# A change to a kernel

A Trainium2 kernel in Tile. Each change is traced through the code before it is run; then its result is given, and at the end why.

## The inputs

From the reference program:

~~~python
D_MODEL = 2048
BATCH = 1
SEQ = 256
DEPTH = 1
EPS = 1e-6
BRANCH_WIDTH = 1024
N_BRANCH = 3
A_HEADS = 8
A_KEY = 128
A_VAL = BRANCH_WIDTH // A_HEADS
A_FDIM = A_HEADS * A_KEY
A_CHUNK = 64
B_HEADS = 8
B_HDIM = BRANCH_WIDTH // B_HEADS
B_CONV = 4
B_C = 8.0
C_HDIM = 64
C_HEADS = BRANCH_WIDTH // C_HDIM
C_GROUPS = 2
C_STATE = 128
C_CONV = 4
C_CHUNK = 128
C_CONV_DIM = BRANCH_WIDTH + 2 * C_GROUPS * C_STATE
SPLITS = (A_FDIM, A_FDIM, BRANCH_WIDTH, BRANCH_WIDTH, BRANCH_WIDTH, BRANCH_WIDTH, BRANCH_WIDTH, C_CONV_DIM, C_HEADS, N_BRANCH * D_MODEL)
IN_COLS = sum(SPLITS)
kernel_name = 'hybrid_hgrn2_rglru_ssd_gated_merge'
_first_inputs = setup_inputs
_narrow_inputs = setup_inputs
~~~

The reference program's inputs, by name, type and shape:

~~~text
x: float32 [1, 256, 2048]
norm_w: float32 [1, 2048]
w_in: float32 [1, 2048, 14864]
hgrn_lb_logits: float32 [1, 1024]
hgrn_norm_w: float32 [1, 1024]
rglru_conv_w: float32 [1, 4, 1024]
rglru_conv_b: float32 [1, 1024]
rglru_wa: float32 [1, 8, 128, 128]
rglru_ba: float32 [1, 8, 128]
rglru_wx: float32 [1, 8, 128, 128]
rglru_bx: float32 [1, 8, 128]
rglru_lambda: float32 [1, 1024]
ssd_conv_w: float32 [1, 4, 1536]
ssd_conv_b: float32 [1, 1536]
ssd_dt_bias: float32 [1, 16]
ssd_a_log: float32 [1, 16]
ssd_d: float32 [1, 16]
ssd_norm_w: float32 [1, 1024]
w_out: float32 [1, 3072, 2048]
final_norm_w: float32 [2048]
~~~

## The kernel

This version passes the check below. Parts that the changes do not touch are left out, as marked.

~~~python
from contextlib import ExitStack
import numpy as np
import concourse.bass as bass
import concourse.tile as tile
from concourse import mybir
from concourse._compat import with_exitstack
F32 = mybir.dt.float32
F32R = mybir.dt.float32r
U8 = mybir.dt.uint8
AF = mybir.ActivationFunctionType
ALU = mybir.AluOpType
P = 128
D = 2048
S = 256
KD = D // P
BW = 1024
EPS = 1e-6
NEG = -1e30
LEVELS = (64, 32, 16, 8, 4, 2)
A_Q, A_F, A_I, A_Z = 0, 1024, 2048, 3072
B_X, B_Z = 4096, 5120
C_Z, C_X, C_DT, GATES = 6144, 7168, 8704, 8720
C_B = C_X + 1024
C_C = C_X + 1280
def plan():
    out = []
    def c(name, *spans):
        out.append((name, "C", spans))
    def t(name, col):
        out.append((name, "T", col))
    def merge(n, cb):
        t(f"gate{n}_{cb}", GATES + n * D + cb * 512)
        out.append((f"wout{n}_{cb}", "O", (n, cb)))
    for g in range(2):
        bc = ((C_B + g * P, P), (C_C + g * P, P))
# ... lines 36 to 56 left out
PLAN = plan()
NT = {"C": 2, "CC": 4, "T": 4, "O": 2}
FIRST = {}
_n = 0
for _name, _kind, _ in PLAN:
    FIRST[_name] = _n
    _n += NT[_kind]
NTILES = _n
LASTH = 2 * NTILES - 4
PC = {}
# ... lines 67 to 71 left out
NPC = _n
CC = {"ident": (0, 128), "cbm": (128, 384), "scan2": (512, 256), "scan": (128, 512)}
EARLY, LATE, NCC = 768, 128, 768
SETS = {AF.Exp: ("exp_and_others", "natural_log_exp_and_others"), AF.Ln: ("natural_log_exp_and_others",), AF.Tanh: ("exp_and_others",),
        AF.Sqrt: ("sqrt_and_others",)}
class Clock:
    LAT = {"pe": 0.25, "act": 0.25, "dve": 0.2, "pool": 0.3}
    def __init__(self):
        self.t = {"pe": 0.0, "act": 0.0, "dve": 0.0, "pool": 0.0}
        self.after, self.end = 0.0, 0.0
        self.stall = 0.0
    def run(self, e, c, after=None):
        s = max(self.t[e], self.after if after is None else after)
        self.t[e] = s + c
        self.end = max(self.end, s + c + self.LAT[e])
        return s + c + self.LAT[e]
class Engine:
    def __init__(self, eng, kind, clock):
        self.eng, self.kind, self.clock = eng, kind, clock
        self.set = None
    def tables(self, func):
        want = SETS.get(func)
        if want and self.set not in want:
            self.set = want[0]
            self.eng.preload_act_table_set(self.set)
            self.clock.run("act", 1.3)
    def cost(self, name, n, k):
        if self.kind == "pe":
            return max(4 * n, 4 * k["lhsT"].shape[-1]) / 2400 if name == "matmul" else 0.11
        if self.kind == "pool":
            return 0.1 + n * (0.00225 if name == "tensor_tensor" else 0.00107)
        if self.kind == "act":
            return 0.12 + n / 1200 + (0.09 if hasattr(k.get("bias"), "shape") or hasattr(k.get("scale"), "shape") else 0)
        if name in ("tensor_scalar", "tensor_copy"):
            return 0.13 + n / 1600
        if name == "reciprocal":
            return 0.1 + n / 158
        return 0.13 + n / 960
    def __getattr__(self, name):
        f = getattr(self.eng, name)
        def call(*a, **k):
            o = k["out"] if "out" in k else a[0]
            n = 1
            for x in o.shape[1:]:
                n *= x
            if self.kind == "act":
                self.tables(k.get("func"))
            self.clock.run(self.kind, self.cost(name, n, k))
            return f(*a, **k)
        return call
class Stream:
    def __init__(self, gen):
        self.gen, self.t, self.needs = gen, 0.0, ""
class Streams:
    NAMES = {"p": "pe", "a": "act", "v": "dve", "g": "pool"}
    def __init__(self, clock, caps):
        self.clock = clock
        self.free = {k: [0.0] * n for k, n in caps.items()}
        self.list, self.pending = [], []
        self.cur = None
        self.ready = lambda: True
    def add(self, gen, t=0.0):
        s = Stream(gen)
        s.t = max(t, self.clock.t["pe"])
        self.list.append(s)
    def get(self, name, needs):
        while not self.free[name]:
            yield ""
        self.cur.t = max(self.cur.t, self.free[name].pop(0))
        yield needs
    def take(self, name):
        self.force(lambda: self.free[name])
        return self.free[name].pop(0)
    def put(self, name):
        self.free[name].append(max(self.clock.end, self.clock.after))
    def step(self, s):
        c = self.clock
        c.after, c.end, self.cur = s.t, 0.0, s
        try:
            s.needs = next(s.gen)
            s.t = max(s.t, c.end)
        except StopIteration:
            self.list.remove(s)
        self.cur = None
        c.after, c.end = 0.0, 0.0
    def fits(self, s):
        t = self.clock.t
        for n in s.needs:
            e = self.NAMES[n]
            if e == "pe":
                if s.t + MARGIN > t["pe"]:
                    return False
            elif s.t > max(t[e], t["pe"]) + TOL or t[e] > t["pe"] + HEAD:
                return False
        return True
    def turn(self):
        n = 0
        for s in list(self.list):
            if self.fits(s):
                was = s.needs
                self.step(s)
                n += was != "" or s.needs != ""
        return n
    def flush(self):
        if self.pending and self.ready():
            self.pending.pop(0)()
    def quantum(self):
        self.flush()
        for _ in range(8):
            if not self.turn():
                break
    def force(self, cond):
        n = 0
        while not cond():
            n += 1
            assert n < 5000, "the streams wait for each other"
            self.flush()
            if not self.turn():
                for s in self.list:
                    if s.needs:
                        t0 = self.clock.t["pe"]
                        self.step(s)
                        self.clock.stall += max(0.0, self.clock.t["pe"] - t0)
                        break
MARGIN = 0.3
TOL = 0.3
HEAD = 4.0
WB = 4
RB = 3
TRACE = True
@with_exitstack
def trunk(ctx, tc, xT, xtok, w, wdt, wax, prm, heads, cst, msk, fnw, out):
    nc = tc.nc
    PSUM = bass.MemoryType.PSUM
    consts = ctx.enter_context(tc.tile_pool(name="consts", bufs=1))
    big = ctx.enter_context(tc.tile_pool(name="big", bufs=1))
    wpool = ctx.enter_context(tc.tile_pool(name="wpool", bufs=WB))
    bop = ctx.enter_context(tc.tile_pool(name="bop", bufs=2))
    gpool = ctx.enter_context(tc.tile_pool(name="gpool", bufs=2))
    pp = ctx.enter_context(tc.tile_pool(name="pp", bufs=2, space=PSUM))
    pm = ctx.enter_context(tc.tile_pool(name="pm", bufs=4, space=PSUM))
    ET = mybir.EngineType
    ctx.enter_context(tc.manual_schedule(engines={ET.PE, ET.Activation, ET.DVE, ET.Pool, ET.SP}))
    ck = Clock()
    act, dve, mm = Engine(nc.scalar, "act", ck), Engine(nc.vector, "dve", ck), Engine(nc.tensor, "pe", ck)
    gpe = Engine(nc.gpsimd, "pool", ck)
    gp, pe = nc.gpsimd, nc.tensor
    st = Streams(ck, {"pm": 1, "cpad": 2, "conv": 1, "gz": 2, "yg": 1, "bc": 1, "f": 2, "q": 2, "A1": 1, "A2": 1, "ls": 1, "lk": 2, "b1": 0, "brd": 2})
    pr = consts.tile([P, NPC], F32, name="pr")
    nc.scalar.dma_start(out=pr, in_=prm)
    act.tables(AF.Ln)
    eps = consts.tile([P, 1], F32, name="eps")
    gp.memset(eps, EPS)
    ones = consts.tile([P, P], F32, name="ones")
    gp.memset(ones, 1.0)
    xc_t = big.tile([P, KD, S], F32, tag="x16", name="xc_t")
    cs = consts.tile([P, NCC], F32, name="cs")
    hp = consts.tile([16, 2], F32, name="hp")
    mk = consts.tile([P, 6, P], U8, name="mk")
    def cc(name):
        o, n = CC[name]
        return cs[:, o:o + n]
    def pc(name, i=0, n=1):
        o = PC[name][0] + i
        return pr[:, o:o + n]
    scwh = consts.tile([P, 60], F32, name="scwh")
    snwh = consts.tile([P, 8], F32, name="snwh")
    hnwh = consts.tile([P, 8], F32, name="hnwh")
    nba = consts.tile([P, 8], F32, name="nba")
    bxh = consts.tile([P, 8], F32, name="bxh")
    dve.tensor_scalar(out=scwh, in0=pr[:, PC["scw"][0]:PC["scw"][0] + 60], scalar1=0.5, scalar2=None, op0=ALU.mult)
    dve.tensor_scalar(out=snwh, in0=pc("snw", 0, 8), scalar1=0.5, scalar2=None, op0=ALU.mult)
    dve.tensor_scalar(out=hnwh, in0=pc("hnw", 0, 8), scalar1=-0.5, scalar2=None, op0=ALU.mult)
    dve.tensor_scalar(out=nba, in0=pc("ba", 0, 8), scalar1=-1.0, scalar2=None, op0=ALU.mult)
    dve.tensor_scalar(out=bxh, in0=pc("bx", 0, 8), scalar1=0.5, scalar2=None, op0=ALU.mult)
    ident = cc("ident")
    def flat(t):
        return t.rearrange("p a b -> p (a b)")
    flags = {}
    def flag(name):
        flags[name] = max(ck.end, ck.after)
    def flagged(name):
        while name not in flags:
            yield ""
        st.cur.t = max(st.cur.t, flags[name])
    raws, parts, there, done = {}, {}, {}, {}
    dma = [2.0]
    def load(t, after):
        if t < NTILES:
            raws[t] = wpool.tile([P, 2048], F32, name="raw", bufs=RB)
            nc.sync.dma_start(out=raws[t], in_=w[t])
            dma[0] = max(dma[0], after + 1.5) + 2.9
            there[2 * t] = there[2 * t + 1] = dma[0] + 0.5
    m1cm, m2cm = tc.tile_pool(name="cb1", bufs=1), tc.tile_pool(name="cb2", bufs=2)
    m1, m2 = m1cm.__enter__(), m2cm.__enter__()
    wd = m1.tile([P, KD * 16], F32, tag="btg", name="wd")
    x_there = []
    def first_loads(t, c0, c1):
        nc.sync.dma_start(out=raws[t][:, c0:c1], in_=w[t][:, c0:c1])
        dma[0] += 1.46 * (c1 - c0) / 1024
    def first_x(k0, k1):
        nc.sync.dma_start(out=xc_t[:, k0:k1], in_=xT[:, k0:k1])
        dma[0] += 1.46 * (k1 - k0) / 4
    for q in range(RB):
        raws[q] = wpool.tile([P, 2048], F32, name="raw", bufs=RB)
# ... lines 277 to 292 left out
    def split(h):
# ... lines 294 to 298 left out
        if h < LASTH:
            hi = wpool.tile([P, 1024], F32R, name="whi")
            lo = wpool.tile([P, 1024], F32R, name="wlo")
            ck.after = max(there[h], done.get(h - WB, 0.0))
        else:
            hi = fin["pool"].tile([P, 1024], F32R, name="whj", bufs=4)
            lo = fin["pool"].tile([P, 1024], F32R, name="wlj", bufs=4)
# ... lines 306 to 311 left out
        ck.after = ck.end = 0.0
        if h % 2:
            del raws[h // 2]
            load(h // 2 + RB, t)
            if h // 2 == 1:
                nc.sync.dma_start(out=cs[:, :EARLY], in_=cst[:, :EARLY])
                nc.sync.dma_start(out=hp, in_=heads)
                nc.sync.dma_start(out=wd, in_=wdt)
    def first_split(u):
        if u == 0:
            parts[0] = [wpool.tile([P, 1024], F32R, name=n) for n in ("whi", "wlo")]
            split_done.add(0)
        hi, lo = parts[0][:2]
        sl = slice(u * 512, u * 512 + 512)
        nc.scalar.copy(out=hi[:, sl], in_=raws[0][:, sl])
        t = ck.run("act", 0.54, there[-1 - u])
        nc.vector.tensor_tensor(out=lo[:, sl], in0=raws[0][:, sl], in1=hi[:, sl].bitcast(F32), op=ALU.subtract)
        t = ck.run("dve", 0.6, t)
        parts[0] = (hi, lo, t)
    hT = big.tile([P, KD, 2, S], F32R, name="hT")
    vt = big.tile([P, 2, BW], F32, name="vt")
    def part(h):
        split(h + WB - 1)
        hi, lo, t = parts.pop(h)
        ck.stall += max(0.0, t - ck.t["pe"])
        ck.t["pe"] = max(t, ck.t["pe"])
        return hi, lo
    def spent(h, last):
        ck.t["pe"] += 0.64
        if last:
            done[h] = ck.t["pe"] + 0.25
        st.quantum()
    def chan_block(name):
        h0 = 2 * FIRST[name]
        ps = pp.tile([P, 2, 512], F32, name="ps")
        for q in range(4):
            hi, lo = part(h0 + q)
            for kk in range(4):
                k = q * 4 + kk
                for ct in range(2):
                    c0 = kk * 256 + ct * 128
                    pe.matmul(ps[:, ct], lhsT=hi[:, c0:c0 + 128], rhs=flat(hT[:, k]), start=k == 0, stop=False)
                    pe.matmul(ps[:, ct, S:], lhsT=lo[:, c0:c0 + 128], rhs=hT[:, k, 0], start=False, stop=k == KD - 1)
                spent(h0 + q, kk == 3)
        return ps
    def first_quarter(ps, q, hi, lo, h):
        passes = [(k, ct, i, j) for k in range(4) for ct in range(2) for i, j in ((0, 0), (0, 1), (1, 0))]
        if h < 2:
            passes.sort(key=lambda p: (p[0] // 2 if h == 0 else 0, p[2] + p[2] + p[3]))
        last = len(passes) - 1
        for n, (kk, ct, i, j) in enumerate(passes):
            c0 = kk * 256 + ct * 128
            pe.matmul(ps[:, ct], lhsT=(hi, lo)[i][:, c0:c0 + 128], rhs=hT[:, q * 4 + kk, j], start=q == 0 and n == 0, stop=q == 3 and n == last)
            if n % 6 == 5:
                spent(h, n == last)
    def chan_pair():
        both = pp.tile([P, 2, 512], F32, name="ps")
# ... lines 369 to 387 left out
    def tok_block(name, hi_ap, lo_ap, nk):
        h0 = 2 * FIRST[name]
        both = pp.tile([P, 2, 512], F32, name="ps")
# ... lines 391 to 402 left out
    def last_block(hi_ap, lo_ap, then):
        ws = []
        for j, c0, c1 in ((0, 0, 512), (1, 0, 256), (1, 256, 512)):
            ps = pp.tile([P, 2, 512], F32, name="ps")[:, 0]
            o = ps[:, c0:c1]
            for k in range(8):
                if j == 0 and k % 2 == 0:
                    ws.append(part(LASTH + k // 2))
                hi, lo = ws[k // 2]
                sl = slice((k % 2) * 512 + c0, (k % 2) * 512 + c1)
                pe.matmul(o, lhsT=hi_ap(k, j), rhs=hi[:, sl], start=k == 0, stop=False)
                pe.matmul(o, lhsT=hi_ap(k, j), rhs=lo[:, sl], start=False, stop=False)
                pe.matmul(o, lhsT=lo_ap(k, j), rhs=hi[:, sl], start=False, stop=k == 7)
                if j == 0:
                    spent(LASTH + k // 2, False)
            then(ps, j, c0, c1)
    def h_hi(k, j):
        return hT[:, k, 0, j * P:(j + 1) * P]
    def h_lo(k, j):
        return hT[:, k, 1, j * P:(j + 1) * P]
    rstd = consts.tile([P, 1, S], F32, name="rstd")
    rtok = consts.tile([P, 2, 2], F32, name="rtok")
    ssum = m1.tile([P, S], F32, tag="yg", name="ssum")
    rv = m1.tile([P, 2, S], F32, tag="br", name="rv")
    st.ready = lambda: "rstd" in flags
    def chunk(q):
        x = xc_t[:, 4 * q:4 * q + 4]
        hi, lo = hT[:, 4 * q:4 * q + 4, 0], hT[:, 4 * q:4 * q + 4, 1]
        ck.after = x_there[q + 1]
        y = bop.tile([P, 2, S], F32, name="boh")
        for kk in range(2):
            act.activation(out=hi[:, kk], in_=x[:, kk], func=AF.Copy, scale=pc("norm_w", 4 * q + kk))
            dve.tensor_scalar(out=y[:, kk], in0=x[:, 2 + kk], scalar1=pc("norm_w", 4 * q + 2 + kk), scalar2=None, op0=ALU.mult)
        ck.after = ck.end
        act.copy(out=hi[:, 2:4], in_=y)
        for kk in range(2):
            low(4 * q + kk)
        ck.after = ck.end
        dve.tensor_tensor(out=lo[:, 2:4], in0=y, in1=hi[:, 2:4].bitcast(F32), op=ALU.subtract)
        xs_at[q] = ck.end
        ck.after = ck.end = 0.0
    def low(k):
        dve.scalar_tensor_tensor(out=hT[:, k, 1], in0=xc_t[:, k], scalar=pc("norm_w", k), in1=hT[:, k, 0].bitcast(F32), op0=ALU.mult, op1=ALU.subtract)
    def first_chunk(u):
        ck.after = x_there[u]
        for k in (2 * u, 2 * u + 1):
            act.activation(out=hT[:, k, 0], in_=xc_t[:, k], func=AF.Copy, scale=pc("norm_w", k))
        for k in (2 * u, 2 * u + 1):
            low(k)
        xs_at[0] = ck.end - 1.5
        ck.after = ck.end = 0.0
    def squares(q):
        x = xc_t[:, 4 * q:4 * q + 4]
        sq = bop.tile([P, 4, S], F32, name="bol")
        act.activation(out=sq, in_=x, func=AF.Square)
        ck.after = ck.end
        gpe.tensor_tensor(out=sq[:, 0:2], in0=sq[:, 0:2], in1=sq[:, 2:4], op=ALU.add)
        if q == 0:
            gpe.tensor_tensor(out=ssum, in0=sq[:, 0], in1=sq[:, 1], op=ALU.add)
        else:
            gpe.tensor_tensor(out=sq[:, 0], in0=sq[:, 0], in1=sq[:, 1], op=ALU.add)
            gpe.tensor_tensor(out=ssum, in0=ssum, in1=sq[:, 0], op=ALU.add)
        ck.after = ck.end = 0.0
    xs_at = {}
    def norm_stream():
        yield from st.get("pm", "p")
        ms = pm.tile([P, 512], F32, name="pmt")
        mm.matmul(ms[:, :S], lhsT=ones, rhs=ssum, start=True, stop=True)
        for j in range(2):
            mm.matmul(ms[:, S + j:S + j + 1], lhsT=ssum[:, j * P:(j + 1) * P], rhs=ones[:, 0:1], start=True, stop=True)
        yield "av"
        r0, v = rv[:, 0], rv[:, 1]
        act.activation(out=r0, in_=ms[:, :S], func=AF.Ln, scale=1.0 / D, bias=eps)
        act.activation(out=r0, in_=r0, func=AF.Exp, scale=-0.5)
        yield "v"
        dve.scalar_tensor_tensor(out=v, in0=ms[:, :S], scalar=D * EPS, in1=r0, op0=ALU.add, op1=ALU.mult)
        dve.tensor_scalar(out=rtok[:, 0], in0=ms[:, S:S + 2], scalar1=1.0 / D, scalar2=EPS, op0=ALU.mult, op1=ALU.add)
        st.put("pm")
        dve.scalar_tensor_tensor(out=v, in0=v, scalar=-0.5 / D, in1=r0, op0=ALU.mult, op1=ALU.mult)
        dve.scalar_tensor_tensor(out=rstd[:, 0], in0=v, scalar=1.5, in1=r0, op0=ALU.add, op1=ALU.mult)
        flag("rstd")
        half = m1.tile([P, 2], F32, name="half")
        gp.memset(half, -0.5)
        gp.tensor_tensor(out=rtok[:, 0], in0=rtok[:, 0], in1=half, op=ALU.pow)
        gp.tensor_scalar(out=rtok[:, 1], in0=rtok[:, 0], scalar1=0.5, scalar2=None, op0=ALU.mult)
        flag("rtok")
    rcoef = consts.tile([P, 8], F32, name="rcoef")
    lt = consts.tile([P, 8], F32, name="lt")
    lsm = consts.tile([P, 8], F32, name="lsm")
    lbv = consts.tile([P, 8], F32, name="lbv")
    lnlb = consts.tile([P, 8], F32, name="lnlb")
    ln1lb = consts.tile([P, 8], F32, name="ln1lb")
    nlnlb = consts.tile([P, 8], F32, name="nlnlb")
    def param_stream():
        yield "a"
        act.activation(out=lt, in_=pc("lam", 0, 8), func=AF.Abs)
        act.activation(out=lt, in_=lt, func=AF.Exp, scale=-1.0)
        act.activation(out=lt, in_=lt, func=AF.Ln, bias=1.0)
        yield "v"
        dve.tensor_scalar(out=rcoef, in0=pc("lam", 0, 8), scalar1=-1.0, scalar2=0.0, op0=ALU.mult, op1=ALU.max)
        dve.tensor_tensor(out=rcoef, in0=rcoef, in1=lt, op=ALU.add)
        dve.tensor_scalar(out=rcoef, in0=rcoef, scalar1=-8.0, scalar2=None, op0=ALU.mult)
        dve.tensor_tensor(out=lsm, in0=pc("lbl", 0, 8), in1=pc("lbl", 0, 8), op=ALU.subtract)
        yield "a"
# ... lines 507 to 510 left out
        dve.tensor_tensor(out=lbv, in0=lsm, in1=lsm, op=ALU.subtract)
        dve.tensor_scalar(out=lnlb, in0=lbv, scalar1=2.0 ** -60, scalar2=None, op0=ALU.max)
        yield "a"
        act.activation(out=lnlb, in_=lnlb, func=AF.Ln)
        act.activation(out=ln1lb, in_=lbv, func=AF.Ln, scale=-1.0, bias=1.0)
        yield "v"
        dve.tensor_scalar(out=lbv, in0=lbv, scalar1=0.0, scalar2=NEG, op0=ALU.is_le, op1=ALU.mult)
        dve.tensor_tensor(out=lnlb, in0=lnlb, in1=lbv, op=ALU.add)
        dve.tensor_scalar(out=nlnlb, in0=lnlb, scalar1=-1.0, scalar2=None, op0=ALU.mult)
        flag("params")
    bo, left = {}, {2: 2, 1: 4, 0: 4}
    ready = {}
    def branch_out(n):
        bo[n] = (bop.tile([P, 8, S], F32R, name="boh"), bop.tile([P, 8, S], F32R, name="bol"))
    def split_branch(n, i, cnt, f):
        h, l = bo[n]
        yield "a"
        act.copy(out=h[:, i:i + cnt], in_=f)
        yield "v"
        dve.tensor_tensor(out=l[:, i:i + cnt], in0=f, in1=h[:, i:i + cnt].bitcast(F32), op=ALU.subtract)
        left[n] -= 1
    def until(name):
        while name not in ready:
            yield ""
        t, when = ready.pop(name)
        st.cur.t = max(st.cur.t, when)
        return t
    def evacuated(name, t):
        ready[name] = (t, ck.end)
        ck.after = ck.end = 0.0
    def joined(o, ps):
        act.copy(out=o, in_=ps[:, :, S:])
        ck.after = ck.end
        dve.tensor_tensor(out=o, in0=o, in1=ps[:, :, 0:S], op=ALU.add)
        dve.tensor_tensor(out=o, in0=o, in1=rstd.broadcast_to([P, 2, S]), op=ALU.mult)
    def silu2(pool, ps, name):
        ck.after = max(st.take("gz"), ck.t["pe"] - 0.4)
        t = pool.tile([P, 2, S], F32, name="gz", bufs=2)
        joined(t, ps)
        th = ps[:, :, 0:S]
        ck.after = ck.end
        act.activation(out=th, in_=t, func=AF.Tanh, scale=0.5)
        ck.after = ck.end
        dve.scalar_tensor_tensor(out=t, in0=th, scalar=1.0, in1=t, op0=ALU.add, op1=ALU.mult)
        evacuated(name, t)
    def padded(pool, ps, name):
        ck.after = max(st.take("cpad"), ck.t["pe"] - 0.4)
        t = pool.tile([P, 2, S + 3], F32, name="cpad", bufs=2)
        gp.memset(t[:, :, 0:3], 0.0)
        if name in ("c_bc0", "c_x00"):
            dve.tensor_tensor(out=t[:, :, 3:], in0=ps, in1=rstd.broadcast_to([P, 2, S]), op=ALU.mult)
        else:
            joined(t[:, :, 3:], ps)
        evacuated(name, t)
    def conv(o, xp, wt, wis, bs, step):
        yield "v"
        for j in range(4):
            for ct in range(2):
                wj = wt[:, wis[ct] + j * step:wis[ct] + j * step + 1]
                xj = xp[:, ct, j:j + S]
                if j == 0:
                    dve.tensor_scalar(out=o[:, ct], in0=xj, scalar1=wj, scalar2=bs[ct], op0=ALU.mult, op1=ALU.add)
                else:
                    dve.scalar_tensor_tensor(out=o[:, ct], in0=xj, scalar=wj, in1=o[:, ct], op0=ALU.mult, op1=ALU.add)
            if j in (1, 2):
                yield "v"
    dt = m1.tile([P, 2, 16], F32, name="dt")
    cum = m1.tile([P, 3, 16], F32, name="cum")
    dram = ctx.enter_context(tc.tile_pool(name="dram", bufs=1, space=bass.MemoryType.DRAM))
    sums = dram.tile([16, S], F32, name="sums")
    wdd = m1.tile([P, KD, 3, 16], F32R, tag="csq", name="wdd")
    def dt_stream():
# ... lines 583 to 589 left out
        dtp = pm.tile([P, 512], F32, name="pmt")
# ... lines 591 to 595 left out
        dtr = m1.tile([16, S], F32, tag="ba_", name="dtr")
        d1 = m1.tile([16, S], F32, tag="br", name="d1")
        rows = m1.tile([16, 2, S], F32, tag="wx", name="rows")
        nea = m1.tile([16, 1], F32, name="nea")
# ... lines 600 to 612 left out
        off = m1.tile([16, 2, 8], F32, name="off")
        gp.memset(off, 0.0)
        run = m1.tile([16, S], F32, tag="btg", name="run")
# ... lines 616 to 621 left out
        gp.dma_start(out=sums, in_=rows[:, 0])
# ... lines 623 to 631 left out
    def conv_silu(pool, name, tag, tiles):
        xp = yield from until(name)
        yield from st.get("conv", "v")
        u = pool.tile([P, 2, S], F32, name=tag)
        th = m1.tile([P, 2, S], F32, name="cth")
# ... lines 637 to 645 left out
    def brd_stream():
        yield from flagged("rows")
        for n in range(4):
            yield from st.get("brd", "")
            t = m2.tile([P, 4, S], F32, name="brd")
            gp.dma_start(out=t, in_=sums[4 * n:4 * n + 4].unsqueeze(0).broadcast_to([P, 4, S]))
            ready[f"brd{n}"] = (t, st.cur.t + (8.0 if n < 1 else 5.0))
    def c_group(g):
# ... lines 654 to 656 left out
        cbp = pm.tile([P, 512], F32, name="pmt")
        mm.matmul(cbp[:, 0:256], lhsT=bc[:, 0, 0:P], rhs=bc[:, 1], start=True, stop=True)
        mm.matmul(cbp[:, 256:384], lhsT=bc[:, 0, P:S], rhs=bc[:, 1, P:S], start=True, stop=True)
        st.put("bc")
        yield "v"
        cbT = m2.tile([P, 384], F32, name="cbT")
        dve.tensor_tensor(out=cbT, in0=cbp[:, 0:384], in1=cc("cbm"), op=ALU.mult)
        st.put("pm")
        cbTs[g] = cbT
        yield from st.get("yg", "")
        ygs[g] = m1.tile([P, 4, S], F32, name="yg")
# ... lines 668 to 670 left out
        sq = m1.tile([P, 4, S], F32, name="csq")
# ... lines 672 to 675 left out
        dve.tensor_tensor(out=sq[:, 0], in0=sq[:, 0], in1=sq[:, 1], op=ALU.add)
        yield from st.get("pm", "p")
        msq = pm.tile([P, 512], F32, name="pmt")
        mm.matmul(msq[:, :S], lhsT=ones, rhs=sq[:, 0], start=True, stop=True)
        yield "a"
        rs = m1.tile([P, S], F32, name="crs")
        act.activation(out=rs, in_=msq[:, :S], func=AF.Ln, scale=1.0 / 2048, bias=eps)
        act.activation(out=rs, in_=rs, func=AF.Exp, scale=-0.5)
        yield "v"
        rv = m1.tile([P, S], F32, tag="csq", name="rv")
        dve.scalar_tensor_tensor(out=rv, in0=msq[:, :S], scalar=2048 * EPS, in1=rs, op0=ALU.add, op1=ALU.mult)
        st.put("pm")
        dve.scalar_tensor_tensor(out=rv, in0=rv, scalar=-0.5 / 2048, in1=rs, op0=ALU.mult, op1=ALU.mult)
        dve.scalar_tensor_tensor(out=rs, in0=rv, scalar=1.5, in1=rs, op0=ALU.add, op1=ALU.mult)
# ... lines 690 to 698 left out
    def c_unit(g, i):
# ... lines 700 to 703 left out
        yield from flagged("dt")
        yield from st.get("pm", "p")
        xtp = pm.tile([P, 2, 4, 64], F32, name="pmt")
        for j in range(2):
            for ct in range(2):
                mm.transpose(xtp[:, j, 2 * ct:2 * ct + 2], xs[:, ct, j * P:(j + 1) * P], identity=ident)
        def decays(ct):
            e = m2.tile([P, 2, 3, P], F32, name="ce")
            for hh in range(2):
                h = h0 + 2 * ct + hh
                for r, j in ((0, 0), (2, 1)):
                    dve.tensor_scalar(out=e[:, hh, r], in0=brd[:, 2 * ct + hh, j * P:(j + 1) * P], scalar1=cum[:, r, h:h + 1], scalar2=0.0, op0=ALU.add, op1=ALU.max)
                act.activation(out=e[:, hh, 1], in_=brd[:, 2 * ct + hh, P:S], func=AF.Exp, scale=-1.0, bias=cum[:, 1, h:h + 1])
            return e
        yield "va"
        xdt = m1.tile([P, 2, 4, 64], F32, name="xdt")
        dve.tensor_tensor(out=xdt, in0=xtp, in1=dt[:, :, h0:h0 + 4].unsqueeze(3).broadcast_to([P, 2, 4, 64]), op=ALU.mult)
        e0 = decays(0)
        yield "av"
        act.activation(out=e0[:, :, 0::2], in_=e0[:, :, 0::2], func=AF.Exp, scale=-1.0)
        e1 = decays(1)
        yield "av"
        yp = pm.tile([P, 2, S], F32, name="pmt")
# ... lines 727 to 729 left out
        dve.tensor_tensor(out=e0, in0=e0, in1=cb2, op=ALU.mult)
        act.activation(out=ev, in_=ev, func=AF.Exp, scale=-1.0)
        yield "pv"
        def outputs(ct, e):
            for hh in range(2):
                o = yp[hh * 64:(hh + 1) * 64, ct]
                mm.matmul(o, lhsT=xdt[:, 0, 2 * ct + hh], rhs=e[:, hh, 0:256], start=True, stop=False)
                mm.matmul(o[:, P:S], lhsT=xdt[:, 1, 2 * ct + hh], rhs=e[:, hh, 256:384], start=False, stop=True)
        outputs(0, e0)
        dve.tensor_tensor(out=e1, in0=e1, in1=cb2, op=ALU.mult)
# ... lines 740 to 743 left out
        for ct in range(2):
            ti = g * 4 + i * 2 + ct
            dve.scalar_tensor_tensor(out=yg[:, 2 * i + ct], in0=xs[:, ct], scalar=pc("sd", ti), in1=yp[:, ct], op0=ALU.mult, op1=ALU.add)
        st.put("pm")
        gz = yield from until(f"c_z{g}{i}")
        yield "v"
        dve.tensor_tensor(out=yg[:, 2 * i:2 * i + 2], in0=yg[:, 2 * i:2 * i + 2], in1=gz, op=ALU.mult)
        st.put("gz")
    def b_unit(i):
# ... lines 753 to 755 left out
        wx = m1.tile([P, 2, 2, P], F32, name="wx")
        gp.dma_start(out=wx, in_=wax[:, i])
        xc = m1.tile([P, 2, S], F32, tag="yg", name="bxc")
        yield from conv(xc, xp, pr, [PC["rcw"][0] + 2 * i + ct for ct in range(2)], [pc("rcb", 2 * i + ct) for ct in range(2)], 8)
        st.put("cpad")
        yield from st.get("pm", "p")
        rps = pm.tile([P, 2, S], F32, name="pmt")
        ips = pm.tile([P, 2, S], F32, name="pmt")
        r = m1.tile([P, 2, S], F32, name="br")
        tg = m1.tile([P, 2, S], F32, name="btg")
        a = m1.tile([P, 2, S], F32, name="ba_")
        th = m1.tile([P, 2, S], F32, tag="cth", name="bth")
        for ct in range(2):
            mm.matmul(rps[:, ct], lhsT=wx[:, ct, 0], rhs=xc[:, ct], start=True, stop=True)
        yield "pa"
        for ct in range(2):
            mm.matmul(ips[:, ct], lhsT=wx[:, ct, 1], rhs=xc[:, ct], start=True, stop=True)
        for ct in range(2):
            h = 2 * i + ct
            act.activation(out=r[:, ct], in_=rps[:, ct], func=AF.Exp, scale=-1.0, bias=nba[:, h:h + 1])
        yield "av"
        dve.tensor_scalar(out=r, in0=r, scalar1=1.0, scalar2=None, op0=ALU.add)
        for ct in range(2):
            h = 2 * i + ct
            act.activation(out=tg[:, ct], in_=ips[:, ct], func=AF.Tanh, scale=0.5, bias=bxh[:, h:h + 1])
        st.put("pm")
        for q in range(4):
            yield "v"
# ... lines 784 to 786 left out
        for ct in range(2):
            h = 2 * i + ct
            act.activation(out=a[:, ct], in_=r[:, ct], func=AF.Exp, scale=rcoef[:, h:h + 1])
            act.activation(out=th[:, ct], in_=r[:, ct], func=AF.Tanh, scale=rcoef[:, h:h + 1])
        act.activation(out=r, in_=a, func=AF.Square)
        yield "v"
        dve.scalar_tensor_tensor(out=r, in0=r, scalar=1.0, in1=th, op0=ALU.add, op1=ALU.mult)
        yield "a"
        act.activation(out=r, in_=r, func=AF.Sqrt, scale=-1.0)
        yield "v"
        dve.memset(a[:, 1, 0:1], 0.0)
        dve.scalar_tensor_tensor(out=tg, in0=r, scalar=0.25, in1=tg, op0=ALU.mult, op1=ALU.mult)
        hs = m1.tile([P, 2, S], F32, tag="xdt", name="bh")
# ... lines 800 to 806 left out
    A = {}
    def open_a():
        a1cm, a2cm = tc.tile_pool(name="a1", bufs=1), tc.tile_pool(name="a2", bufs=2)
        A["cms"] = (a2cm, a1cm)
        A[1], A[2] = a1cm.__enter__(), a2cm.__enter__()
        A["kl"] = [A[1].tile([P, 256 if n < 2 else 512], F32, name=f"kl{L}") for n, L in enumerate(LEVELS)]
        A["k0"] = A[1].tile([P, 512], F32, name="k0")
        gp.dma_start(out=cs[:, LATE:LATE + 512], in_=cst[:, EARLY:])
        mkf = A[1].tile([P, 6, P], F32, tag="ql", name="mkf")
        gp.dma_start(out=mkf, in_=msk)
        for t in A["kl"][2:]:
            gp.memset(t, 0.0)
        gp.tensor_copy(out=mk, in_=mkf)
    def halves(t, L):
        v = t.rearrange("p (n two l) -> p n two l", two=2, l=L)
        return v[:, :, 0], v[:, :, 1]
    def a_unit(i):
# ... lines 824 to 827 left out
        l1 = a1.tile([P, 512], F32, name="l1")
        lk = a2.tile([P, 512], F32, name="lk")
        act.activation(out=l1, in_=f, func=AF.Abs)
        act.activation(out=l1, in_=l1, func=AF.Exp, scale=-1.0)
        act.activation(out=l1, in_=l1, func=AF.Ln, bias=1.0)
        yield from st.get("ls", "v")
        ls = a1.tile([P, 512], F32, name="ls")
        dve.scalar_tensor_tensor(out=ls, in0=f, scalar=0.0, in1=l1, op0=ALU.min, op1=ALU.subtract)
        hs = [(2 * i + ct, slice(ct * S, ct * S + S)) for ct in range(2)]
        for h, sl in hs:
            dve.tensor_scalar(out=ls[:, sl], in0=ls[:, sl], scalar1=ln1lb[:, h:h + 1], scalar2=None, op0=ALU.add)
        yield "v"
        dve.tensor_scalar(out=f, in0=f, scalar1=-1.0, scalar2=0.0, op0=ALU.mult, op1=ALU.min)
# ... lines 841 to 843 left out
        for h, sl in hs:
            act.activation(out=f[:, sl], in_=ls[:, sl], func=AF.Abs, bias=nlnlb[:, h:h + 1])
        act.activation(out=f, in_=f, func=AF.Exp, scale=-1.0)
        act.activation(out=f, in_=f, func=AF.Ln, bias=1.0)
        yield "v"
# ... lines 849 to 853 left out
        b = a1.tile([P, 512], F32, name="b")
        c = a1.tile([P, 512], F32, name="c")
        fo = a1.tile([P, 256], F32, name="fo")
# ... lines 857 to 860 left out
        ql = a1.tile([P, 7, 256], F32, name="ql")
        for n, L in enumerate(LEVELS):
            yield "v"
            c0, _ = halves(c, L)
            b0, b1 = halves(b, L)
            kd = kl[n].rearrange("p (n l) -> p n l", l=L) if n < 2 else halves(kl[n], L)[0]
            ref = b0[:, :, L - 1:L].broadcast_to([P, 256 // L, L])
            ka = a2.tile([P, 256], F32, name="ka")
            kav = ka.rearrange("p (n l) -> p n l", l=L)
            dve.tensor_tensor(out=kav, in0=c0, in1=ref, op=ALU.add)
            qv = ql[:, n].rearrange("p (n l) -> p n l", l=L)
            if L != 64:
# ... lines 873 to 879 left out
        rx = a1.tile([P, 2, 2], F32, name="rx")
        dve.tensor_tensor(out=rx[:, :, 0:1], in0=b4[:, :, 0, 63:64], in1=b4[:, :, 1, 63:64], op=ALU.add)
        dve.tensor_copy(out=rx[:, :, 1:2], in_=b4[:, :, 1, 63:64])
        kx = a1.tile([P, 2, 2, 64], F32, name="kx")
# ... lines 884 to 901 left out
        dve.tensor_tensor(out=q4[:, :, P:], in0=q4[:, :, 1:P:2], in1=fo.rearrange("p (w l) -> p w l", w=4), op=ALU.mult)
        yield from st.get("pm", "p")
        op = pm.tile([P, 2, S], F32, name="pmt")
        for ct in range(2):
            h = 2 * i + ct
            p1 = pm.tile([P, 4, 2, 64], F32, name="pmt")
            p2 = pm.tile([P, 512], F32, name="pmt")
            p3 = pm.tile([P, 2, 192], F32, name="pmt")
            p2v = p2[:, 0:256].rearrange("p (n j u) -> p n j u", n=2, j=2)
            px = p2[:, 256:384]
            for j in range(2):
                ts = slice(ct * S + j * P, ct * S + (j + 1) * P)
                mm.matmul(p3[:, j], lhsT=k0[:, ts], rhs=q[:, ct, j], start=True, stop=True)
            for n in (4, 5, 2, 3, 0, 1):
                for j in range(2):
                    t0 = ct * S + j * P
                    qs = ql[:, n, ct * P + j * 64:ct * P + (j + 1) * 64]
                    if n > 1:
                        mm.matmul(p1[:, n, j] if n < 4 else p2v[:, n - 4, j], lhsT=kl[n][:, t0:t0 + P], rhs=qs, start=True, stop=True)
                    elif n == 0:
                        mm.matmul(p1[0:64, n, j], lhsT=kl[n][:, ct * P + j * 64:ct * P + (j + 1) * 64], rhs=qs, start=True, stop=True)
                    else:
                        for u in (0, 1):
                            mm.matmul(p1[64 * u:64 * u + 32, n, j, 32 * u:32 * u + 32], lhsT=kl[n][:, ct * P + j * 64 + 32 * u:ct * P + j * 64 + 32 * u + 32], rhs=qs[:, 32 * u:32 * u + 32], start=True, stop=True)
                if n in (5, 3):
                    yield "p"
            mm.matmul(px, lhsT=flat(kx[:, ct]), rhs=ql[:, 6, ct * P:(ct + 1) * P], start=True, stop=True)
            yield "va"
            sc = a2.tile([P, 3, P], F32, name="sc")
# ... lines 931 to 945 left out
            hv = slice(h * P, h * P + P)
            mm.matmul(op[:, ct], lhsT=vt[:, 0, hv], rhs=flat(sc[:, 0:2]), start=True, stop=False)
            mm.matmul(op[:, ct, P:S], lhsT=vt[:, 1, hv], rhs=sc[:, 2], start=False, stop=True)
            if ct == 0:
                yield "p"
        st.put("q")
        yield "a"
        osq = a1.tile([P, 512], F32, tag="b", name="osq")
        act.activation(out=osq, in_=flat(op), func=AF.Square)
        yield "p"
        om = pm.tile([P, 512], F32, name="pmt")
        mm.matmul(om, lhsT=ones, rhs=osq, start=True, stop=True)
        yield "a"
        act.activation(out=osq, in_=om, func=AF.Ln, scale=1.0 / P, bias=eps)
        act.activation(out=osq, in_=osq, func=AF.Exp, scale=-0.5)
        rq = a1.tile([P, 512], F32, tag="c", name="rq")
        act.activation(out=rq, in_=osq, func=AF.Square, scale=(0.5 / P) ** 0.5)
        yield "v"
        gz = yield from until(f"a_z{i}")
        of = a1.tile([P, 2, S], F32, tag="ql", name="of")
        dve.scalar_tensor_tensor(out=rq, in0=om, scalar=P * EPS, in1=rq, op0=ALU.add, op1=ALU.mult)
        for ct in range(2):
            h = 2 * i + ct
            dve.scalar_tensor_tensor(out=of[:, ct], in0=op[:, ct], scalar=hnwh[:, h:h + 1], in1=osq[:, ct * S:ct * S + S], op0=ALU.mult, op1=ALU.mult)
        st.put("pm")
        dve.scalar_tensor_tensor(out=gz, in0=rq.rearrange("p (c s) -> p c s", c=2), scalar=-1.5, in1=gz, op0=ALU.add, op1=ALU.mult)
        yield "v"
        dve.tensor_tensor(out=of, in0=of, in1=gz, op=ALU.mult)
        st.put("gz")
        yield from split_branch(0, 2 * i, 2, of)
        st.put("A2")
    xacc, fin, gts = {}, {}, {}
    def copied(pool, ps, tag, name):
        ck.after = max(st.take(tag), ck.t["pe"] - 0.4)
        if tag == "q":
            t = pool.tile([P, 2, 2, 192], F32, name=tag, bufs=2)
            o, ps, r = t[:, :, :, 0:P], ps.rearrange("p c (i j s) -> p c i j s", i=2, j=2), rstd.rearrange("p o (j s) -> p o j s", j=2)
            for c in range(2):
                act.copy(out=o[:, c], in_=ps[:, c, 1])
            ck.after = ck.end
            dve.tensor_tensor(out=o, in0=o, in1=ps[:, :, 0], op=ALU.add)
            dve.tensor_tensor(out=o, in0=o, in1=r.broadcast_to([P, 2, 2, P]), op=ALU.mult)
        else:
            t = pool.tile([P, 512], F32, name=tag, bufs=2)
            joined(t.rearrange("p (c s) -> p c s", c=2), ps)
        evacuated(name, t)
    def values(ps, i):
        st.force(lambda: "rtok" in flags)
        ck.after = ck.t["pe"] - 0.4
        for j in range(2):
            act.activation(out=vt[:, j, i * 512:(i + 1) * 512], in_=ps[j], func=AF.Copy, scale=rtok[:, 0, j:j + 1])
    def gates(ps):
        ck.after = ck.t["pe"] - 0.4
        for j in range(2):
            gts[j] = gpool.tile([P, 512], F32, name="gt")
            act.activation(out=gts[j], in_=ps[j], func=AF.Tanh, scale=rtok[:, 1, j:j + 1])
    def merged(ps, n, cb):
        for j in range(2):
            later(merge_in, ps[j], n, cb, j, 0, 512)
    def merge_in(ps, n, cb, j, c0, c1):
        xa = xacc[0][:, j, cb * 512 + c0:cb * 512 + c1]
        g = gts[j][:, c0:c1]
        dve.scalar_tensor_tensor(out=g, in0=g, scalar=1.0, in1=ps[:, c0:c1], op0=ALU.add, op1=ALU.mult)
        dve.scalar_tensor_tensor(out=xa, in0=g, scalar=0.5, in1=xa, op0=ALU.mult, op1=ALU.add)
        if n == 0:
            t = fin["pool"].tile([P, 512], F32, name="fsq", bufs=2)
            p = cb + c0 // 256
            act.activation(out=t[:, c0:c1], in_=xa, func=AF.Square, accum_out=fin["fs"][:, j, p:p + 1])
            later(dve.tensor_tensor, out=xa, in0=xa, in1=fin["fw"][:, cb * 512 + c0:cb * 512 + c1], op=ALU.mult)
    def last_merge(ps, j, c0, c1):
        merge_in(ps, 0, 3, j, c0, c1)
        if c1 < 512:
            return
        while st.pending:
            st.flush()
        xa, tot = xacc[0], fin["tot"][:, j:j + 1]
        dve.reduce_sum(out=tot, in_=fin["fs"][:, j], axis=mybir.AxisListType.X)
        dve.tensor_scalar(out=tot, in0=tot, scalar1=1.0 / D, scalar2=EPS, op0=ALU.mult, op1=ALU.add)
        gp.tensor_tensor(out=tot, in0=tot, in1=fin["half"][:, 0:1], op=ALU.pow)
        for q in range(4):
            o = xa[:, j, q * 512:q * 512 + 512]
            if q % 2:
                dve.tensor_scalar(out=o, in0=o, scalar1=tot, scalar2=None, op0=ALU.mult)
            else:
                act.activation(out=o, in_=o, func=AF.Copy, scale=tot)
            nc.sync.dma_start(out=out[j, :, q * 512:q * 512 + 512], in_=o)
    def later(f, *a, **k):
        def go():
            f(*a, **k)
            ck.after = ck.end = 0.0
        st.pending.append(go)
    for name, kind, arg in PLAN:
        if kind == "CC":
            pss = chan_pair()
            st.add(norm_stream(), ck.t["pool"])
            st.add(param_stream())
            st.add(dt_stream())
            st.add(brd_stream())
            for n, ps in zip(name.split(), pss):
                later(padded, m2, ps, n)
            st.add(c_group(0))
        elif kind == "C":
            if name == "c_z00":
                branch_out(2)
                branch_out(1)
            if name == "a_f0":
                st.force(lambda: left[1] == 0 and not st.list)
                m2cm.__exit__(None, None, None)
                m1cm.__exit__(None, None, None)
                open_a()
                branch_out(0)
            ps = chan_block(name)
            st.force(lambda: "rstd" in flags)
            what, i = name[:3], name[-1]
            if what in ("c_b", "c_x", "b_x"):
                later(padded, m2, ps, name)
                if what == "c_b":
                    st.add(c_group(int(i)))
                if what == "b_x":
                    st.add(b_unit(int(i)))
            elif what in ("c_z", "b_z"):
                later(silu2, m2, ps, name)
            elif what == "a_z":
                later(silu2, A[2], ps, name)
            else:
                later(copied, A[2], ps, what[2], name)
                if what == "a_f":
                    st.add(a_unit(int(i)))
        elif kind == "T":
            ps = tok_block(name, h_hi, h_lo, KD)
            if name[:3] == "a_i":
                later(values, ps, int(name[-1]))
            else:
                later(gates, ps)
        else:
            n, cb = arg
            if cb == 0 and n == 2:
                xacc[0] = big.tile([P, 2, D], F32, tag="x16", name="xacc")
                gp.dma_start(out=xacc[0], in_=xtok)
            if cb == 0:
                st.force(lambda: left[n] == 0)
            if n == 0 and cb == 0:
                for cm in A["cms"]:
                    cm.__exit__(None, None, None)
                fin["pool"] = ctx.enter_context(tc.tile_pool(name="fin", bufs=1))
                fin["fw"] = fin["pool"].tile([P, D], F32, name="fw")
                gp.dma_start(out=fin["fw"], in_=fnw)
                fin["fs"] = fin["pool"].tile([P, 2, 5], F32, name="fs")
                fin["tot"] = fin["pool"].tile([P, 2], F32, name="tot")
                dve.memset(fin["fs"], 0.0)
                fin["half"] = fin["pool"].tile([P, 2], F32, name="half")
                dve.memset(fin["half"], -0.5)
            bh, bl = bo[n]
            b_hi, b_lo = (lambda k, j: bh[:, k, j * P:(j + 1) * P]), (lambda k, j: bl[:, k, j * P:(j + 1) * P])
            if n == 0 and cb == 3:
                last_block(b_hi, b_lo, last_merge)
                continue
            ps = tok_block(name, b_hi, b_lo, 8)
            merged(ps, n, cb)
    st.force(lambda: not st.list and not st.pending)
    if TRACE:
        print("model:", {k: round(v, 1) for k, v in ck.t.items()}, "stall", round(ck.stall, 1))
def pack_weights(w_in, w_out):
    tiles = np.empty((NTILES, P, 2048), np.float32)
    wi = w_in.reshape(KD, P, -1)
    wo = w_out.reshape(24, P, D)
    for name, kind, arg in PLAN:
        first = FIRST[name]
        if kind == "CC":
            two = [np.concatenate([wi[:, :, a:a + n] for a, n in spans], axis=2) for spans in arg]
            blk = np.stack([b.reshape(4, 4, P, 256) for b in two], axis=1).reshape(32, P, 256)
            per = 8
        elif kind == "C":
            blk = np.concatenate([wi[:, :, a:a + n] for a, n in arg], axis=2)
            per = 8
        elif kind == "T":
            blk = wi[:, :, arg:arg + 512]
            per = 4
        else:
            n, cb = arg
            blk = wo[n * 8:n * 8 + 8, :, cb * 512:cb * 512 + 512]
            per = 4
        for t in range(NT[kind]):
            tiles[first + t] = blk[t * per:(t + 1) * per].transpose(1, 0, 2).reshape(P, 2048)
    return tiles
def constants():
    p = np.arange(P)
    tri = (p[:, None] <= p[None, :])
    cst = np.zeros((P, EARLY + 512), np.float32)
    def put(name, a):
        o, n = CC[name]
        if name == "scan":
            o += EARLY - LATE
        cst[:, o:o + n] = a
    put("ident", np.eye(P))
    put("cbm", np.concatenate([tri, np.ones((P, P)), tri], axis=1))
    put("scan", (np.arange(512) % 64 != 0)[None, :])
    put("scan2", (np.arange(256) % 16 != 0)[None, :])
    msk = np.zeros((P, 6, 2, 64), np.float32)
    msk[:, 0] = (p[:, None] == 2 * np.arange(64)[None, :])[:, None, :]
    for n, L in list(enumerate(LEVELS))[2:]:
        t = np.arange(P).reshape(-1, 2, L)[:, 1].reshape(-1)
        ok = (p[:, None] // (2 * L) == t[None, :] // (2 * L)) & (p[:, None] % (2 * L) < L)
        msk[:, n] = ok[:, None, :]
    return cst, msk.reshape(P, 6, P)
def kernel(**inputs):
# ... lines 1152 to 1156 left out
    def put(name, v):
        o, n = PC[name]
        prm[:, o:o + n] = v
    def cols(v):
        return v.reshape(-1, P).T
# ... lines 1162 to 1172 left out
    put("snw", cols(a["ssd_norm_w"]))
    heads = np.stack([a["ssd_dt_bias"].reshape(-1), a["ssd_a_log"].reshape(-1)], axis=1)
    w_in = a["w_in"].reshape(D, -1)
    wab = np.stack([a["rglru_wa"].reshape(4, 2, P, P), a["rglru_wx"].reshape(4, 2, P, P)], axis=2)
    cst, msk = constants()
    arrays = {
# ... lines 1179 to 1190 left out
    args = [nc.dram_tensor(n, v.shape, mybir.dt.from_np(v.dtype), kind="ExternalInput").ap() for n, v in arrays.items()]
    out = nc.dram_tensor("out_0_dram", (2, P, D), F32, kind="ExternalOutput").ap()
# ... lines 1193 to 1197 left out
~~~

## The check

Each version is built for the chip and then run in the instruction-level simulator with its race detector on. The run must end, and the outputs must be finite and agree with the reference within bounds. A version can fail by a data race, a semaphore race, a deadlock, NaN or inf, wrong values, a read of memory that it has not written, or a refusal by the build. The simulator fills memory that was never written with NaN and refuses most reads of bytes that still belong to an earlier tile. Tile gives a tile its slot at its first write; tiles of one tag take their slots in the order in which the code first writes them, while other ready work may be reordered; a deadlock over slots is found when the kernel is built. The race detector takes semaphore waits and drains, with what follows from them, as order. Queue order serves between TensorE's matmuls and transposes, except in the row-tile case below; on another engine it does not order a compute instruction's write after an earlier compute instruction's read, whatever the distance. It also counts as data races, when nothing orders them, two engines on one PSUM bank and 32-partition quadrant, reads included; two matmuls from different row tiles of one tiling mode into one bank and quadrant; and two Pool instructions in which different Q7 cores both read or both write the same 16 partitions, the cores being counted from each operand's start partition. A wait on an engine's compute instruction covers its earlier compute instructions. Most reads of SBUF or PSUM bytes last written under another tensor's name are refused, padding included.

## Change 1, to the kernel above

~~~diff
--- before.py
+++ after.py
@@ -198,6 +198,7 @@
 HEAD = 4.0
 WB = 4
 RB = 3
+WARM = 10
 TRACE = True
 @with_exitstack
 def trunk(ctx, tc, xT, xtok, w, wdt, wax, prm, heads, cst, msk, fnw, out):
@@ -224,6 +225,9 @@
     gp.memset(eps, EPS)
     ones = consts.tile([P, P], F32, name="ones")
     gp.memset(ones, 1.0)
+    warm = pm.tile([P, P], F32, name="pmt")
+    for _ in range(WARM):
+        pe.matmul(warm, lhsT=ones, rhs=ones, start=True, stop=True)
     xc_t = big.tile([P, KD, S], F32, tag="x16", name="xc_t")
     cs = consts.tile([P, NCC], F32, name="cs")
     hp = consts.tile([16, 2], F32, name="hp")
@@ -1011,24 +1015,25 @@
             t = fin["pool"].tile([P, 512], F32, name="fsq", bufs=2)
             p = cb + c0 // 256
             act.activation(out=t[:, c0:c1], in_=xa, func=AF.Square, accum_out=fin["fs"][:, j, p:p + 1])
-            later(dve.tensor_tensor, out=xa, in0=xa, in1=fin["fw"][:, cb * 512 + c0:cb * 512 + c1], op=ALU.mult)
+            later(dve.scalar_tensor_tensor, out=xa, in0=xa, scalar=D ** 0.5, in1=fin["fw"][:, cb * 512 + c0:cb * 512 + c1], op0=ALU.mult, op1=ALU.mult)
     def last_merge(ps, j, c0, c1):
+        tot, n = fin["tot"][:, j], 3 + c0 // 256
+        if c1 == 512:
+            dve.reduce_sum(out=tot[:, 0:1], in_=fin["fs"][:, j, 0:n], axis=mybir.AxisListType.X)
+            dve.tensor_scalar(out=tot[:, 0:1], in0=tot[:, 0:1], scalar1=D * EPS, scalar2=None, op0=ALU.add)
         merge_in(ps, 0, 3, j, c0, c1)
         if c1 < 512:
             return
+        gp.tensor_scalar(out=tot[:, 1:2], in0=fin["fs"][:, j, n:n + 1], scalar1=tot[:, 0:1], scalar2=-0.5, op0=ALU.add, op1=ALU.pow)
         while st.pending:
             st.flush()
-        xa, tot = xacc[0], fin["tot"][:, j:j + 1]
-        dve.reduce_sum(out=tot, in_=fin["fs"][:, j], axis=mybir.AxisListType.X)
-        dve.tensor_scalar(out=tot, in0=tot, scalar1=1.0 / D, scalar2=EPS, op0=ALU.mult, op1=ALU.add)
-        gp.tensor_tensor(out=tot, in0=tot, in1=fin["half"][:, 0:1], op=ALU.pow)
-        for q in range(4):
-            o = xa[:, j, q * 512:q * 512 + 512]
-            if q % 2:
-                dve.tensor_scalar(out=o, in0=o, scalar1=tot, scalar2=None, op0=ALU.mult)
+        for c, w, on in ((0, 256, dve), (1024, 512, act), (256, 256, dve), (512, 512, dve), (1536, 512, dve)):
+            o = xacc[0][:, j, c:c + w]
+            if on is dve:
+                dve.tensor_scalar(out=o, in0=o, scalar1=tot[:, 1:2], scalar2=None, op0=ALU.mult)
             else:
-                act.activation(out=o, in_=o, func=AF.Copy, scale=tot)
-            nc.sync.dma_start(out=out[j, :, q * 512:q * 512 + 512], in_=o)
+                act.activation(out=o, in_=o, func=AF.Copy, scale=tot[:, 1:2])
+            nc.sync.dma_start(out=out[j, :, c:c + w], in_=o)
     def later(f, *a, **k):
         def go():
             f(*a, **k)
@@ -1091,10 +1096,7 @@
                 fin["fw"] = fin["pool"].tile([P, D], F32, name="fw")
                 gp.dma_start(out=fin["fw"], in_=fnw)
                 fin["fs"] = fin["pool"].tile([P, 2, 5], F32, name="fs")
-                fin["tot"] = fin["pool"].tile([P, 2], F32, name="tot")
-                dve.memset(fin["fs"], 0.0)
-                fin["half"] = fin["pool"].tile([P, 2], F32, name="half")
-                dve.memset(fin["half"], -0.5)
+                fin["tot"] = fin["pool"].tile([P, 2, 2], F32, name="tot")
             bh, bl = bo[n]
             b_hi, b_lo = (lambda k, j: bh[:, k, j * P:(j + 1) * P]), (lambda k, j: bl[:, k, j * P:(j + 1) * P])
             if n == 0 and cb == 3:
~~~

### Trace

1. The diff, in order.
 - `WARM = 10`: a new module constant.
 - `warm = pm.tile([P, P], F32, name="pmt")` with ten `pe.matmul(warm, lhsT=ones, rhs=ones, ...)`: one PSUM bank under tag `pmt`, reading `ones`.
 - `merge_in`: the late multiply becomes `scalar_tensor_tensor` with `D ** 0.5`, on `xacc` and `fw`.
 - `last_merge`: a partial `reduce_sum` over `fs[:, j, 0:n]` moves ahead of `merge_in`; a Pool `tensor_scalar` with add and pow makes `tot[:, 1:2]`; five output pieces replace four.
 - Setup: `tot` becomes [P, 2, 2]; `half` and both memsets go.

2. Warm matmuls. `ones` is fully written by `gp.memset(ones, 1.0)` just above, under its own name, so the first matmul has a cross-engine dependency that Tile tracks. The operands are 128x128, and fp32 like those of the existing `mm.matmul(ms[:, :S], lhsT=ones, rhs=ssum, ...)`. The output is 512 bytes per partition, inside one bank. Ten matmuls with `start=True` into one bank from one engine and one row tile go by queue order, and the Trainium skill says matmuls start and complete in program order.

3. Does a never-read `warm` tile hold a slot for ever? `pm` has four buffers. The tile's release depends on its accessors, which are the ten matmuls only; all of them finish once `ones` is set. In `a_unit`, `op` stays live while `p1`, `p2`, `p3` are taken for ct 0 and again for ct 1. A strict rotation would therefore already collide with `op`; slots come from a free pool, and one earlier tile moves nothing into a cycle. Each later `pmt` tile is first written by PE, ordered behind the warm ones, with a transpose or a matmul that has `start=True`, so leftover bits and values of 128.0 do not enter any sum.

4. Scale algebra. Before: x * fw * (sum/D + EPS)^-0.5. Now: x * sqrt(D) * fw * (sum + D*EPS)^-0.5. Since (sum + D*EPS) = D * (sum/D + EPS), the factor D^-0.5 cancels `D ** 0.5`. The Square that fills `fs` reads `xa` inside `merge_in` before the deferred multiply runs, so the sum is of unscaled values. The multiply in place on `xa` has three SBUF operands at partition 0 and an immediate; it is legal on VectorE.

5. Columns of `fs`. p = cb + c0 // 256.
 - j=0: cb 0, 1, 2 write columns 0, 1, 2; the last block calls `then(ps, 0, 0, 512)`, p = 3. In `last_merge` n = 3 + 0 = 3, so the reduce reads 0:3 and Pool adds column 3. Column 4 is not written and not read.
 - j=1: first call c0=0, c1=256: n=3, c1 is not 512, so no reduce; `merge_in` writes column 3 and the function returns. Second call c0=256: n=4, reduce reads 0:4, `merge_in` writes column 4, Pool adds column 4.
 So no sum takes an unwritten column, and the removed `dve.memset(fin["fs"], 0.0)` was needed only because the old reduce covered all five. Does `accum_out` itself need a zero there? The Trainium skill describes ScalarE's accumulator as the engine's own, adding along the free dim, then given as an output; the column is a destination, not a seed.

6. Is column 2 written when the early reduce is issued? The old code drained `st.pending` first; now the reduce precedes that loop. `merged(ps, 0, 2)` queues two `merge_in` entries, and each appends one multiply: four entries. In `merge`, `gate0_3` is appended before `wout0_3`, so the whole gate block comes after. `tok_block` is partly left out, so its count of `spent` calls is not relied on. In `last_block` the j == 0 loop alone calls `spent` eight times (k = 0..7), and each `quantum` flushes one entry as `st.ready` is true. Queue: two merges, two multiplies, then `gates`: at most five entries from this tail, below eight. Earlier entries had the same drains of the preceding blocks. So both `merge_in` calls for cb 2 are issued before `then` first runs, on both j, and the Square that writes column 2 precedes the reduce in the trace. The ACT to DVE dependency is Tile's.

7. `gts` across this: `gates` stands behind the cb 2 merges in the list, so it neither overtakes them nor is missing when `merge_in(ps, 0, 3, ...)` runs.

8. New `tot`. `fin["tot"][:, j]` is [P, 2]. Column 0 is first written by `reduce_sum`, read and rewritten by the DVE add, then read by Pool; column 1 is first written by Pool, then read by DVE and ACT as a [P, 1] scalar. No byte is read before a write. The same-engine read after write needs a semaphore, by the Trainium skill; Tile tracks it from the accesses. The two j halves use different bytes. The `half` tile's only reader in this part, the old pow, is gone; the `half` in `norm_stream` is a separate tile.

9. The Pool instruction: `gp.tensor_scalar(... scalar1=tot[:, 0:1], scalar2=-0.5, op0=ALU.add, op1=ALU.pow)`. All operands are SBUF, fp32, [P, 1], start partition 0, so each core stays on its 16 partitions. Both forms exist separately in the code: `gp.tensor_scalar` with an immediate, and `gp.tensor_tensor` with `ALU.pow`; pointer plus immediate appears on DVE in `conv`. The Trainium skill does not say whether pow is accepted in this Pool form; this remains the residual risk. The base is a sum of squares plus D*EPS, about 0.002, hence positive and finite.

10. Output pieces: 0..256, 1024..1536, 256..512, 512..1024, 1536..2048 cover 0..2048 once. The name `w` in the loop is local to `last_merge`; `load` still sees the outer `w`. The drain `while st.pending` precedes the loop, so every multiply of row j is issued before its scale: one for j=0, two pieces for j=1. Each DMA reads `o` after the in-place scale, a dependency of Tile's.

11. Slots in `fin`: `fs` is now first written by the Square's accumulator output instead of a memset. `half` vanishes and `tot` grows from 8 to 16 bytes per partition; no growth in total. No later tile shares these tags, so no slot cycle arises.

12. Weighing. No fault was found. The riskiest new access is the early read of `fs[:, j, 0:n]`, closed by the eight `spent` calls in `last_block` and by n = 3 + c0 // 256. The only open point is acceptance of the Pool add-pow form. The forecast is that the version passes.

Verdict before the run: it passes the check (chance of passing: 82 in 100).

### Result

The version was refused by the build.

~~~text
AssertionError: tensor_scalar on nc.gpsimd: op0=add and op1=pow must each be one of bypass, add, subtract, mult, max, min, is_equal, is_gt, is_ge, is_le, is_lt, the Pool engine's TENSOR_SCALAR op set (neuron-cc: NCC_IXCG966 "Instruction engine check failed (Pool)"; a bit-vector op pair is a Vector-engine-only form there, NCC_IBIR766). not_equal and the bit-vector ops run on nc.vector.tensor_scalar; divide, pow, mod and abs_max on neither engine's tensor_scalar
  line 1196, in kernel: trunk(tc, *args, out)
  line 1103, in trunk: last_block(b_hi, b_lo, last_merge)
  line 422, in last_block: then(ps, j, c0, c1)
  line 1027, in last_merge: gp.tensor_scalar(out=tot[:, 1:2], in0=fin["fs"][:, j, n:n + 1], scalar1=tot[:, 0:1], scalar2=-0.5, op0=ALU.add, op1=ALU.pow)
~~~

## Trying a fix

The build refuses `gp.tensor_scalar` with `op0=ALU.add, op1=ALU.pow`: Pool's tensor_scalar set has add but not pow, and the message rules pow out on the Vector engine's tensor_scalar too. Step 9 left this form open without settling it. The change fused the last add with the power in `last_merge` and removed `fin["half"]`, the tensor exponent of the old `gp.tensor_tensor(..., op=ALU.pow)`. That tensor form passed the check before, and `norm_stream` still uses it. A repair has to supply the sum of `tot[:, 0:1]` and column `n` of `fs`, then its power -0.5 by the tensor form, with the exponent tile back. Two Pool instructions keep the early partial sum and the late finish on Pool as the change placed them. No other printed tensor_scalar uses pow.

~~~diff
--- before.py
+++ after.py
@@ -1025,5 +1025,6 @@
         if c1 < 512:
             return
-        gp.tensor_scalar(out=tot[:, 1:2], in0=fin["fs"][:, j, n:n + 1], scalar1=tot[:, 0:1], scalar2=-0.5, op0=ALU.add, op1=ALU.pow)
+        gp.tensor_tensor(out=tot[:, 1:2], in0=fin["fs"][:, j, n:n + 1], in1=tot[:, 0:1], op=ALU.add)
+        gp.tensor_tensor(out=tot[:, 1:2], in0=tot[:, 1:2], in1=fin["half"][:, 0:1], op=ALU.pow)
         while st.pending:
             st.flush()
@@ -1098,4 +1099,6 @@
                 fin["fs"] = fin["pool"].tile([P, 2, 5], F32, name="fs")
                 fin["tot"] = fin["pool"].tile([P, 2, 2], F32, name="tot")
+                fin["half"] = fin["pool"].tile([P, 2], F32, name="half")
+                dve.memset(fin["half"], -0.5)
             bh, bl = bo[n]
             b_hi, b_lo = (lambda k, j: bh[:, k, j * P:(j + 1) * P]), (lambda k, j: bl[:, k, j * P:(j + 1) * P])
~~~

Both new Pool instructions are tensor_tensor forms that the passing kernel already used, add and pow. Their operands are written fp32 [P, 1] columns from partition 0, so every Q7 core stays on its own partitions, and Tile orders the in-place pow after the add. The restored tile puts `fin` 8 bytes per partition above the original before padding, a small risk. What the refusal may have hidden is `accum_out` into columns of `fs` without a memset, or the unread `warm` tile. Chance of passing: 88 in 100.

The patched version passed the check.

The run confirms the split form, the returned `half` and the first writes of `fs` by `accum_out`; nothing ran on a chip. The patch cures the fault for the check. It gives up the fused Pool instruction and one of the two removed memsets. Two phrases mislead. The early partial sum is not on Pool, for `dve.reduce_sum` forms it; the late add and power are. Nor does a repair have to take the power by the tensor form: `norm_stream` also forms a power of -0.5 by `AF.Ln` and then `AF.Exp` with `scale=-0.5`. No other printed place needs mending.

## Why change 1 failed

The rule comes from the build's message: an op is accepted per engine and per instruction form, and both ops of a Pool `tensor_scalar` must be in its set, which holds `add` but not `pow`. Shapes and values play no part in this refusal. Before the change the exponent came from a tensor, in `gp.tensor_tensor(out=tot, in0=tot, in1=fin["half"][:, 0:1], op=ALU.pow)`, so the power did not come under this rule.

On a chip. The build refuses this version, so no program exists and nothing reaches a chip.

The trace in hindsight. Step 9 reached the right instruction and left it open. It noted that `gp.tensor_scalar` with an immediate and `gp.tensor_tensor` with `ALU.pow` each stand in the code, then let the two precedents stand together for a combination that neither shows. Step 12 forecast a pass over that open point. Step 9 also miscites `conv` for a pointer plus an immediate: its `tensor_scalar` takes `wj` and `bs[ct]`, and `b_unit` passes pointers for both; the pair stands in `decays`, with `cum[:, r, h:h + 1]` and `0.0`.

The printed code held a warning. `norm_stream` allocates `half`, fills it with -0.5 and calls `gp.tensor_tensor(out=rtok[:, 0], in0=rtok[:, 0], in1=half, op=ALU.pow)`; its next line is a `gp.tensor_scalar` with an immediate. The removed tail also kept a constant tile only for its exponent. Two constant tiles where an immediate would do suggest that the immediate form is closed, though only the message states the rule.

Step 11's balance of bytes, counted before padding, held only because `half`, 8 bytes, was dropped; in the patched version it is back, and the run shows that the space suffices. The column counts of step 5 hold against the printed lines, and so does step 6's count of five entries against eight flushes; that older entries were already drained rests on `tok_block`, which is partly left out. The patched version changes neither count.

To carry over. When a change folds an ALU op into another instruction form, check that op against the set allowed for that engine and that form; `pow` in a Pool `tensor_tensor` does not show that a Pool `tensor_scalar` takes it.
